# Trunk of state-space, attention and feed-forward layers over 512 tokens

A Trainium2 kernel in Tile, and a series of changes to it. Each change is traced through the code, then its result is given.

The kernel runs 512 tokens of width 1024 through a Mamba layer, a feed-forward layer, an attention layer and a second feed-forward layer. Most weights arrive by DMA in units of eight 128 by 128 blocks, are split into `hi` and `lo` parts in tiles of tag `w`, and are used in groups of three matmuls by `mm3` or `mm3_rows`. PSUM is shared by the tags `acc` (2 banks), `seg` (4) and `mi` (2); larger SBUF tiles share the 33 slots of `b4`. The second feed-forward layer forms most products by a seven-product scheme in `factors`, `rights` and `seven`. Tile derives the semaphores from the operands of each instruction and gives out the slots; in blocks under `manual_schedule` the code fixes the order of an engine.

## The inputs

The reference program's inputs, by name, type and shape:

~~~text
x: float32 [1, 512, 1024]
c: float32 [1, 1024]
mod_w: float32 [2, 1024, 6144]
mod_b: float32 [2, 6144]
norm_pre_mix: float32 [2, 1024]
norm_post_mix: float32 [2, 1024]
norm_pre_ffn: float32 [2, 1024]
norm_post_ffn: float32 [2, 1024]
ffn_w_in: float32 [2, 1024, 5632]
ffn_w_out: float32 [2, 2816, 1024]
ssm_w_in: float32 [1, 1024, 5152]
ssm_conv_w: float32 [1, 4, 3072]
ssm_conv_b: float32 [1, 3072]
ssm_dt_bias: float32 [1, 32]
ssm_a_log: float32 [1, 32]
ssm_d: float32 [1, 32]
ssm_norm: float32 [1, 2048]
ssm_w_out: float32 [1, 2048, 1024]
kv_norm: float32 [1024]
kv_mod_w: float32 [1024, 2048]
kv_mod_b: float32 [2048]
w_kv: float32 [1024, 1536]
cmp_pos_k: float32 [32, 64]
cmp_w1_k: float32 [2048, 256]
cmp_w2_k: float32 [256, 64]
cmp_pos_v: float32 [32, 64]
cmp_w1_v: float32 [2048, 256]
cmp_w2_v: float32 [256, 64]
nsa_w_q: float32 [1, 1024, 1072]
nsa_w_o: float32 [1, 1024, 1024]
~~~

## The kernel

This version passes the check below. Parts that the changes do not touch are left out, as marked.

~~~python
from contextlib import ExitStack
import numpy as np
import concourse.bass as bass
import concourse.tile as tile
from concourse import mybir
from concourse._compat import with_exitstack
F32 = mybir.dt.float32
F32R = mybir.dt.float32r
BF16 = mybir.dt.bfloat16
I32 = mybir.dt.int32
AF = mybir.ActivationFunctionType
OP = mybir.AluOpType
AX = mybir.AxisListType
P = 128
S = 512
D = 1024
DFF = 2816
KD = D // P
KF = DFF // P
DI = 2048
KI = DI // P
EPS = 1e-6
NEG = -1.0e30
N_ACC = 2
MODS_SSM = (0, 0, 0, 4, 8)
MODS_FFN = (3, 4)
MODS_BEHIND = (40, 41, 42)
PLAIN = 5
FULL = [slice(0, S)]
HALVES = [slice(0, S // 2), slice(S // 2, S)]
def run(steps):
    for _ in steps:
        pass
class Weights:
    def __init__(self, kern, dram, start=0):
        self.kern, self.dram = kern, dram
        self.unit, self.skip, self.left = start // 8, start % 8, 0
        self.queue = []
    def prefetch(self):
        self.queue.append(self.kern.split_unit(self.dram[self.unit]))
        self.unit += 1
    def next(self, count=1):
        if self.left == 0:
            if not self.queue:
                self.prefetch()
            self.hi, self.lo = self.queue.pop(0)
            self.left, self.skip = 8 - self.skip, 0
        i = 8 - self.left
        self.left -= count
        assert self.left >= 0
        return (self.hi[:, i * P:(i + count) * P], self.lo[:, i * P:(i + count) * P])
    def held(self):
        assert self.left == 0
        hi, lo = self.kern.split_unit(self.dram[self.unit], held=True)
        self.unit += 1
        return [(hi[:, i * P:(i + 1) * P], lo[:, i * P:(i + 1) * P]) for i in range(8)]
class Late:
    def __init__(self, kern):
        self.kern, self.flat, self.made = kern, [], {}
    def add(self, x):
        self.flat.append(x)
    def __len__(self):
        return len(self.flat)
    def __getitem__(self, k):
        if k not in self.made:
            m = self.kern.big(dt=F32R)
            self.kern.split(m[:, 0], m[:, 1], self.flat[k])
            self.made[k] = (m[:, 0], m[:, 1])
        return self.made[k]
class Kernel:
    def __init__(self, ctx, tc, a):
        self.tc, self.nc, self.a = tc, tc.nc, a
        pool = lambda name, bufs=1, **kw: ctx.enter_context(tc.tile_pool(name=name, bufs=bufs, **kw))
        self.const = pool("const")
        self.rawp = pool("rawp", 4)
        self.wp = pool("wp", 6)
        self.t2 = pool("t2", 8)
        self.b4 = pool("b4", 33)
        self.small = pool("small", 2)
        self.psum = pool("psum", 3, space=bass.MemoryType.PSUM)
        self.dram = pool("dram", 1, space=bass.MemoryType.DRAM)
    def acc(self):
        return self.psum.tile([P, 512], F32, name="acc", bufs=N_ACC)
    def seg(self):
        return self.psum.tile([P, 512], F32, name="seg", bufs=6 - N_ACC)
    def banks(self, n, i=0):
        if n == 2:
            return [self.acc(), self.acc()] if i == 0 else [self.seg(), self.seg()]
        return [self.acc() for _ in range(min(n, N_ACC))] + [self.seg() for _ in range(n - N_ACC)]
    def mi(self):
        return self.psum.tile([P, 512], F32, name="mi", bufs=2)
    def tmp(self, shape=(P, 512), dt=F32):
        return self.t2.tile(list(shape), dt, name="t2")
    def big(self, shape=(P, 2, 512), dt=F32):
        return self.b4.tile(list(shape), dt, name="b4")
    def split(self, hi, lo, src, bias=None):
        nc = self.nc
        if bias is None:
            nc.scalar.activation(hi, src, AF.Copy)
            nc.vector.tensor_tensor(out=lo, in0=src, in1=hi.bitcast(F32), op=OP.subtract)
        else:
            nc.scalar.activation(hi, src, AF.Identity, bias=bias)
            nc.vector.scalar_tensor_tensor(out=lo, in0=src, scalar=bias, in1=hi.bitcast(F32),
                                           op0=OP.add, op1=OP.subtract)
    def split_unit(self, dram, held=False):
        nc = self.nc
        raw = self.rawp.tile([P, 1024], F32, name="raw")
        nc.sync.dma_start(raw, dram)
        if held:
            hi, lo = self.big((P, 1024), F32R), self.big((P, 1024), F32R)
        else:
            hi, lo = (self.wp.tile([P, 1024], F32R, name="w") for _ in range(2))
        self.split(hi, lo, raw)
        return hi, lo
    def mm3(self, ps, wh, wl, xh, xl, start, stop, more=False):
        nc = self.nc
        nc.tensor.matmul(ps, wh, xh, start=start, stop=False, skip_group_check=more)
        nc.tensor.matmul(ps, wh, xl, start=False, stop=False, skip_group_check=more)
        nc.tensor.matmul(ps, wl, xh, start=False, stop=stop, skip_group_check=more)
    def linear(self, weights, x, ps=None):
        ps = self.acc() if ps is None else ps
        for k, (xh, xl) in enumerate(x):
            wh, wl = weights.next()
            self.mm3(ps, wh, wl, xh, xl, k == 0, k == len(x) - 1)
        return ps
    def product(self, ps, x, w, start):
        for k in range(4):
            ks = slice(k * P, (k + 1) * P)
            self.mm3(ps, w[:, 0, ks], w[:, 1, ks], x[k][0], x[k][1], start and k == 0, k == 3, more=True)
    def factors(self, h, x, ks):
        nc = self.nc
# ... lines 132 to 134 left out
        u = {}
        for name, k0, sl in (("11", 0, HALVES[0]), ("21", 0, HALVES[1]), ("22", 4, HALVES[1]), ("12", 4, HALVES[0])):
            u[name] = self.tmp((P, 2, 256))
            for k, (hi, lo) in enumerate(part(k0, sl)):
                nc.vector.tensor_tensor(out=u[name][:, k], in0=hi.bitcast(F32), in1=lo.bitcast(F32), op=OP.add)
        s1, s2, s3 = (self.tmp((P, 2, 256)) for _ in range(3))
        nc.vector.tensor_tensor(out=s1, in0=u["21"], in1=u["22"], op=OP.add)
        nc.vector.tensor_tensor(out=s2, in0=s1, in1=u["11"], op=OP.subtract)
        nc.vector.tensor_tensor(out=s3, in0=u["11"], in1=u["21"], op=OP.subtract)
        nc.gpsimd.tensor_tensor(out=u["12"], in0=u["12"], in1=s2, op=OP.subtract)
        def done(name, s):
            t = self.big((P, 2, 2, 256), F32R)
            self.split(t[:, 0], t[:, 1], s)
            x.setdefault(name, []).extend((t[:, 0, k], t[:, 1, k]) for k in range(2))
        done("s2", s2)
        done("s3", s3)
        done("s1", s1)
        yield
        done("s4", u["12"])
    def rights(self, dram, i):
        nc = self.nc
        xr, yr = (self.rawp.tile([P, 1024], F32, name="raw") for _ in range(2))
        nc.sync.dma_start(xr, dram[i])
        nc.sync.dma_start(yr, dram[i + 1])
        b11, b12, b21, b22 = xr[:, 0:512], xr[:, 512:1024], yr[:, 0:512], yr[:, 512:1024]
        t1, t2, t3, t4 = (self.st.tile([P, 512], F32, name="st") for _ in range(4))
        nc.gpsimd.tensor_tensor(out=t1, in0=b12, in1=b11, op=OP.subtract)
        nc.gpsimd.tensor_tensor(out=t2, in0=b22, in1=t1, op=OP.subtract)
        nc.gpsimd.tensor_tensor(out=t3, in0=b22, in1=b12, op=OP.subtract)
        nc.gpsimd.tensor_tensor(out=t4, in0=b21, in1=t2, op=OP.subtract)
        out = {}
        for name, src in (("b11", b11), ("b21", b21), ("t2", t2), ("t3", t3), ("t1", t1), ("b22", b22), ("t4", t4)):
            out[name] = (lambda src=src: self.split_half(src))
        return out
    def seven(self, dram, units, x, done, first):
        nc = self.nc
        late = None
        for i in list(units) + [None]:
            if i is not None:
                w = first if i == units[0] else self.rights(dram, i)
                one, two = self.acc(), self.seg()
                pa, pb = self.tmp(), self.tmp((P, 256))
                b1, b2, b3 = one[:, 0:256], two[:, 0:256], two[:, 256:512]
                self.product(b1, x["a11"], w["b11"](), True)
                nc.scalar.activation(pa[:, 0:256], b1, AF.Copy)
                self.product(b3, x["a12"], w["b21"](), True)
                nc.vector.tensor_tensor(out=pa[:, 0:256], in0=pa[:, 0:256], in1=b3, op=OP.add)
            if late is not None:
                j, lw, l1, l2, la, lb = late
                self.product(l1, x["s4"], lw["b22"](), False)
                self.product(l2, x["a22"], lw["t4"](), False)
                nc.vector.tensor_tensor(out=la[:, 256:512], in0=la[:, 256:512], in1=l2, op=OP.add)
                done(j, la, lb, l1)
                late = None
            if i is not None:
                self.product(b1, x["s2"], w["t2"](), False)
                nc.scalar.activation(pa[:, 256:512], b1, AF.Copy)
                self.product(b2, x["s3"], w["t3"](), True)
                self.product(b1, x["s1"], w["t1"](), False)
                nc.scalar.activation(pb, b1, AF.Copy)
                nc.vector.tensor_tensor(out=pb, in0=pb, in1=b2, op=OP.add)
                late = (i, w, b1, b2, pa, pb)
    def split_half(self, src):
        w = self.wp.tile([P, 2, 512], F32R, name="w")
        self.split(w[:, 0], w[:, 1], src)
        return w
    def linear_start(self, weights, x, count, parts):
        pss = self.banks(count)
        ws = [weights.held() for _ in range(count)]
        for sl in parts:
            for ps, w in zip(pss, ws):
                for k, (xh, xl) in enumerate(x):
                    self.mm3(ps[:, sl], w[k][0], w[k][1], xh[:, sl], xl[:, sl], k == 0, k == len(x) - 1)
        return pss
    def mod(self, n, behind=False):
        nc = self.nc
        raw = self.rawp.tile([P, 1024], F32, name="raw")
        nc.sync.dma_start(raw, self.a["mod"][n])
        i = nc.vector.scalar_tensor_tensor(out=raw, in0=raw, scalar=1.0, in1=self.cs, op0=OP.mult, op1=OP.mult,
                                           accum_out=self.modc[:, n:n + 1])
        if behind:
            self.tc.keep_in_program_order(i)
        nc.vector.tensor_tensor(out=self.modc[:, n:n + 1], in0=self.modc[:, n:n + 1],
                                in1=self.col("mod_b", n), op=OP.add)
    def mod_cols(self, first):
        return self.modc[:, first:first + KD]
    def col(self, name, i=0, n=1):
        o = VEC[name][0] + i
        return self.vec[:, o:o + n]
    def scale_cols(self, gain, mod0, plus):
        o = self.const.tile([P, KD], F32, name=f"sc_{gain[0]}_{gain[1]}")
        self.nc.vector.scalar_tensor_tensor(out=o, in0=self.mod_cols(mod0), scalar=float(plus),
                                            in1=self.col(gain[0], gain[1], KD), op0=OP.add, op1=OP.mult)
        return o
    def rsqrt(self, sums, n):
        nc = self.nc
        w = sums.shape[-1]
        v = self.small.tile([P, 4], F32, name="v")[:, 0:w]
        nc.vector.tensor_scalar(v, sums, -0.5 / n, -0.5 * EPS, op0=OP.mult, op1=OP.add)
        y0 = self.small.tile([P, 4], I32, name="y0")[:, 0:w]
        nc.vector.tensor_scalar(y0, v.bitcast(I32), -0.5, 519526879.0, op0=OP.mult, op1=OP.add)
        y = y0.bitcast(F32)
        t = self.small.tile([P, 4], F32, name="t")[:, 0:w]
        for i in range(3):
# ... lines 239 to 244 left out
            y2 = self.small.tile([P, 4], F32, name="y2")[:, 0:w]
            nc.vector.scalar_tensor_tensor(out=y2, in0=t, scalar=1.5, in1=y, op0=OP.add, op1=OP.mult)
            y = y2
        return y
    def rstd(self, sums, n):
        nc = self.nc
        ps = self.mi()
        for t in range(4):
            nc.tensor.matmul(ps[:, t:t + 1], sums[:, t * P:(t + 1) * P], self.ones[:, 0:1], start=True, stop=True)
        y = self.rsqrt(ps[:, 0:4], n)
        ps = self.mi()
        for t in range(4):
            nc.tensor.transpose(ps[:, t * P:(t + 1) * P], y[:, t:t + 1].to_broadcast([P, P]), self.ident)
        return ps
    def unit_rows(self, x, out):
        nc = self.nc
        n = len(x)
        s = self.small.tile([P, 4], F32, name="sx", bufs=4)[:, 0:n]
# ... lines 263 to 274 left out
    def turned(self, xn, k, count=1):
        ps = self.mi()
        n = len(xn)
        for j in range(count):
            for t in range(n):
                at = (j * n + t) * P
                self.nc.tensor.transpose(ps[:, at:at + P], xn[t][:, (k + j) * P:(k + j + 1) * P], self.ident)
        return [ps[:, j * n * P:(j + 1) * n * P] for j in range(count)]
    def modulate(self, h, src, scale, shift, k, sl):
        nc = self.nc
        u = self.tmp((P, sl.stop - sl.start))
        if k % 2:
            nc.vector.tensor_scalar(u, src, scale[:, k:k + 1], shift[:, k:k + 1], op0=OP.mult, op1=OP.add)
        else:
            nc.scalar.activation(u, src, AF.Identity, scale=scale[:, k:k + 1], bias=shift[:, k:k + 1])
        self.split(h[k][0][:, sl], h[k][1][:, sl], u)
    def rows(self, cols):
        nc = self.nc
        o = self.big((P, D))
        for i in range(2):
            ps = self.mi()
            for j in range(4):
                nc.tensor.transpose(ps[:, j * P:(j + 1) * P], cols[:, 4 * i + j:4 * i + j + 1].to_broadcast([P, P]),
                                    self.ident)
            nc.scalar.activation(o[:, i * 512:(i + 1) * 512], ps, AF.Copy)
        return o
    def pairs(self, n):
        out = []
        for _ in range(n):
            t = self.big(dt=F32R)
            out.append((t[:, 0], t[:, 1]))
        return out
    def mm3_rows(self, ps, x, t, wh, wl, start, stop):
        nc = self.nc
        ts = slice(t * P, (t + 1) * P)
        nc.tensor.matmul(ps, x[0][:, ts], wh, start=start, stop=False)
        nc.tensor.matmul(ps, x[0][:, ts], wl, start=False, stop=False)
        nc.tensor.matmul(ps, x[1][:, ts], wh, start=False, stop=stop)
    def project_out(self, dram, x, x_src, gain, x_dst, first=None, after=None, mods=(), held=()):
        nc = self.nc
        nk = len(x)
        row = self.rows(gain)
        sq = self.small.tile([P, 2, 4], F32, name="sq")
        yg = [None] * 4
        def evacuate(ps, t, c):
            junk = self.tmp()
            nc.scalar.activation(junk, ps, AF.Square, accum_out=sq[:, c, t:t + 1])
            if yg[t] is None:
                yg[t] = self.big((P, D))
            cs = slice(512 * c, 512 * c + 512)
            nc.vector.tensor_tensor(out=yg[t][:, cs], in0=ps, in1=row[:, cs], op=OP.mult)
        cols = [0, 1]
        if first is not None:
            cols = [1]
            weights = Weights(self, dram)
            pss = first
            for k in range(nk):
                wh, wl = weights.next(4)
                for t in range(4):
                    self.mm3_rows(pss[t], x[k], t, wh, wl, k == 0, k == nk - 1)
                if k < len(mods):
                    self.mod(mods[k])
            for t in range(4):
                evacuate(pss[t], t, 0)
        xin = self.load_x(x_src)
        held = list(held)
        for i in range(2):
            if first is not None:
                weights = Weights(self, dram, 4 * nk)
            elif i == 0:
                held += [self.split_unit(dram[k], held=True) for k in range(len(held), nk)]
            ts = [2 * i, 2 * i + 1]
            pss = self.banks(2, i) if first is not None else self.banks(4, i)
            apart = nk if held else 6
            kept = []
            for k in range(nk):
                for ci, c in enumerate(cols):
                    if held:
                        wh, wl = (w[:, 512 * c:512 * c + 512] for w in held[k])
                    else:
                        wh, wl = weights.next(4)
                    if k >= nk - apart:
                        kept.append((k, ci, wh, wl))
                        continue
                    for t in ts:
                        self.mm3_rows(pss[2 * ci + t - ts[0]], x[k], t, wh, wl, k == 0, k == nk - 1)
            for t in ts:
                for k, ci, wh, wl in kept:
                    self.mm3_rows(pss[2 * ci + t - ts[0]], x[k], t, wh, wl, k == 0, k == nk - 1)
                for ci, c in enumerate(cols):
                    evacuate(pss[2 * ci + t - ts[0]], t, c)
            for part in ([t] for t in ts) if after is None else [ts]:
                lo, hi = part[0], part[-1] + 1
                s = self.small.tile([P, 2], F32, name="s")[:, 0:hi - lo]
# ... lines 369 to 379 left out
    def constants(self, places, name):
        t = self.big((P, sum(n for _, n in places.values())))
        self.nc.sync.dma_start(t, self.a[name])
        return lambda key: t[:, places[key][0]:places[key][0] + places[key][1]]
    def load_x(self, src):
        out = []
        for t in range(4):
            out.append(self.big((P, D)))
            self.nc.sync.dma_start(out[t], src[t])
        return out
    def x_scratch(self, name):
        return self.dram.tile([4, P, D], F32, name=name)
    def run(self, out):
        nc = self.nc
        a = self.a
        self.vec = self.const.tile([P, NVEC], F32, name="vec")
        self.modc = self.const.tile([P, 112], F32, name="modc")
        self.ident = self.const.tile([P, P], F32, name="ident")
        self.identb = self.const.tile([P, P], BF16, name="identb")
        self.ones = self.const.tile([P, P], F32, name="ones")
        crow = self.rawp.tile([P, D], F32, name="raw")[0:1]
# ... lines 401 to 415 left out
        self.ffn(1, h, xc, out)
    def before(self, gain, mod0, keep=None):
        h, scales = [], []
        def after(xn, sl):
            if not h:
                h.extend(self.pairs(KD))
                scales.append(self.scale_cols(gain, mod0 + 8, 1.0))
            scale = scales[0]
            for k in range(0, KD, 2):
                src = self.turned(xn, k, 2)
                for j in range(2):
                    self.modulate(h, src[j], scale, self.mod_cols(mod0), k + j, sl)
                    if keep is not None:
                        self.nc.scalar.activation(keep[k + j][:, sl], src[j], AF.Copy)
        return h, after
    def ffn(self, i, h, x_src, x_dst):
        nc = self.nc
        win = Weights(self, self.a[f"ffn_in{i}"])
# ... lines 434 to 457 left out
    def ffn_seven(self, win, h, pss, x_src, x_dst):
# ... lines 459 to 461 left out
        def tile(f):
            if f % 2 == 0:
                flat.append(self.big())
            return flat[f // 2][:, f % 2]
        def start(f, pa, pb):
            s = self.tmp()
            nc.scalar.activation(s, pa, AF.Silu)
            m = tile(f)
            nc.vector.tensor_tensor(out=m, in0=s, in1=pb, op=OP.mult)
            mid.add(m)
        es = ExitStack()
        self.st = es.enter_context(self.tc.tile_pool(name="seven", bufs=5))
# ... lines 474 to 497 left out
        def done(i, a, b, b1):
            nc.scalar.activation(a, a, AF.Silu)
            m = tile(i // 2)
            nc.vector.tensor_tensor(out=m[:, 0:256], in0=a[:, 0:256], in1=b1, op=OP.mult)
            nc.vector.tensor_tensor(out=m[:, 256:512], in0=a[:, 256:512], in1=b, op=OP.mult)
            mid.add(m)
# ... lines 504 to 506 left out
        return self.project_out(self.a["ffn_out1"], mid, x_src, gain, x_dst, [self.seg() for _ in range(4)])
    def conv(self, ps, j):
        nc = self.nc
        t = self.tmp()
        nc.scalar.activation(t, ps, AF.Identity, scale=self.col("conv_w", 3 * 24 + j), bias=self.col("conv_b", j))
        for i in (1, 2, 3):
            nc.vector.scalar_tensor_tensor(out=t[:, i:S], in0=ps[:, 0:S - i], scalar=self.col("conv_w", (3 - i) * 24 + j),
                                           in1=t[:, i:S], op0=OP.mult, op1=OP.add)
        return t
    def steps(self, ps, c):
# ... lines 517 to 537 left out
        dt = self.keep.tile([P, 4, 32], F32, name="dt")
        nc.vector.scalar_tensor_tensor(out=dt.rearrange("p b h -> p (b h)"), in0=p, scalar=2.0, in1=m,
                                       op0=OP.mult, op1=OP.add)
        al = self.keep.tile([P, 32], F32, name="al")
# ... lines 542 to 559 left out
        self.nacs = self.keep.tile([P, 4, 32], F32, name="nacs")
        nc.vector.tensor_scalar(self.nacs, acs, -1.0, None, op0=OP.mult)
        self.tdt = self.keep.tile([P, 2, 32], F32, name="tdt")
# ... lines 563 to 567 left out
        for b in range(4):
            nc.tensor.transpose(pt[0:32, b * P:(b + 1) * P], acs[:, b], self.ident)
        at = self.tmp((32, 512))
        nc.scalar.activation(at, pt[0:32, :], AF.Copy)
        self.acsd = self.dram.tile([32, S], F32, name="acsd")
        nc.sync.dma_start(self.acsd, at)
        self.dt = dt
    def mamba(self, x, x_src, x_dst):
        nc = self.nc
        with ExitStack() as es:
            self.keep = es.enter_context(self.tc.tile_pool(name="ssm", bufs=1))
# ... lines 579 to 583 left out
            scale = self.const.tile([P, KD], F32, name="sc_first")
            pss = self.banks(6)
            for k in range(KD):
                self.mod(k)
                self.mod(8 + k)
                nc.vector.scalar_tensor_tensor(out=scale[:, k:k + 1], in0=self.modc[:, 8 + k:9 + k], scalar=1.0,
                                               in1=self.col("pre_mix", k), op0=OP.add, op1=OP.mult)
                self.modulate(h, self.turned(xn, k)[0], scale, self.mod_cols(0), k, FULL[0])
                for n in range(6):
                    wh, wl = w.next()
                    self.mm3(pss[n], wh, wl, h[k][0], h[k][1], k == 0, k == KD - 1)
            yn, xo = [], []
            def split_group(g):
                for u in yn[g]:
                    m = self.big(dt=F32R)
                    self.split(m[:, 0], m[:, 1], u)
                    xo.append((m[:, 0], m[:, 1]))
            mods = range(16, 24)
            for g in range(4):
                tiles = [16 + g, 20 + g] + [4 * g + j for j in range(4)]
                u = [self.big() for _ in range(3)]
                u = [u[i // 2][:, i % 2] for i in range(6)]
                zs = []
                if g == 0:
                    with self.tc.manual_schedule(engines={mybir.EngineType.Activation}):
                        w.prefetch()
                        w.prefetch()
                        steps = self.steps(pss[0], c)
                        next(steps)
                        next(steps)
                        ts = [self.conv(pss[i + 1], tiles[i]) for i in range(2)]
                        next(steps)
                        ts += [self.conv(pss[i + 1], tiles[i]) for i in range(2, 5)]
                        w.prefetch()
                        ts.append(self.conv(self.linear(w, h), tiles[5]))
                        for i in range(6):
                            nc.scalar.activation(u[i], ts[i], AF.Silu)
                        z = [self.big(), self.big()]
                        w.prefetch()
                        zs.append(self.gate(w, h, z[0][:, 0]))
                        w.prefetch()
                        run(steps)
                        zs.append(self.gate(w, h, z[0][:, 1], self.seg()))
                        zs.append(self.gate(w, h, z[1][:, 0], self.seg()))
                else:
                    for i in range(6):
                        nc.scalar.activation(u[i], self.conv(self.linear(w, h), tiles[i]), AF.Silu)
                for j in mods[MODS_SSM[g]:MODS_SSM[g + 1]]:
                    self.mod(j)
                yn.append(self.ssd(g, u[0], u[1], u[2:], w, h, c, zs))
                if g:
                    split_group(g - 1)
            split_group(3)
            gain = self.scale_cols(("post_mix", 0), 16, 0.0)
            h, after = self.before(("pre_ffn", 0), 24)
            self.project_out(self.a["ssm_out"], xo, x_src, gain, x_dst, self.banks(4), after, range(24, 40))
        return h
    def gate(self, w, h, out, ps=None):
        ps = self.linear(w, h, ps)
        self.nc.scalar.activation(out, ps, AF.Silu)
        return out
    def exponents(self, hd, c):
        nc = self.nc
        e = self.big((P, 768))
        nc.sync.dma_start(e[:, 0:512], self.acsd[hd:hd + 1, :].to_broadcast([P, 512]))
        v = e[:, 0:512].rearrange("p (k b l) -> p k b l", k=2, b=2)
        mask = c("mask_t")[:, None, :].to_broadcast([P, 2, P])
        nc.gpsimd.tensor_tensor(out=e[:, 512:768].rearrange("p (k l) -> p k l", k=2), in0=v[:, :, 1], in1=mask,
                                op=OP.add)
        nc.gpsimd.tensor_tensor(out=v[:, :, 0], in0=v[:, :, 0], in1=mask, op=OP.add)
        return e
    def ssd(self, g, bt, ct, xs, w, h, c, zs):
        nc = self.nc
        es = [self.exponents(8 * g + i, c) for i in range(2)]
        ea = self.big((P, 4, 256))
        for i in range(2):
            nc.sync.dma_start(ea[64 * i:64 * i + 64],
                              self.acsd[8 * g + i:8 * g + 8:2, 256:512][None].to_broadcast([64, 4, 256]))
        nc.scalar.activation(ea, ea, AF.Exp)
        cb = self.big((P, 768))
        ps = self.mi()
        for k in range(2):
            nc.tensor.matmul(ps[:, k * 256:(k + 1) * 256], bt[:, k * 256:k * 256 + P], ct[:, k * 256:(k + 1) * 256],
                             start=True, stop=True)
        nc.scalar.activation(cb[:, 0:512], ps, AF.Copy)
        ps = self.mi()
        for k in range(2):
            nc.tensor.matmul(ps[:, k * P:(k + 1) * P], bt[:, k * 256 + P:(k + 1) * 256],
                             ct[:, k * 256 + P:(k + 1) * 256], start=True, stop=True)
        for k in range(2):
            nc.tensor.transpose(ps[:, 256 + k * P:256 + (k + 1) * P], bt[:, k * P:(k + 1) * P], self.ident)
        nc.scalar.activation(cb[:, 512:768], ps[:, 0:256], AF.Copy)
        btok = self.tmp((P, 2, P))
        nc.vector.tensor_copy(out=btok.rearrange("p a b -> p (a b)"), in_=ps[:, 256:512])
        xd = [self.big((P, 2, 512)) for _ in range(2)]
        tx = self.big((P, 2, 512))
        for b in range(4):
            ps = self.mi()
            for j in range(4):
                nc.tensor.transpose(ps[:, j * P:(j + 1) * P], xs[j][:, b * P:(b + 1) * P], self.ident)
            v = ps.rearrange("p (h d) -> p h d", d=64)
            hs = slice(8 * g, 8 * g + 8)
            nc.vector.tensor_tensor(out=xd[b // 2][:, b % 2].rearrange("p (h d) -> p h d", d=64), in0=v,
                                    in1=self.dt[:, b, hs, None].to_broadcast([P, 8, 64]), op=OP.mult)
            if b < 2:
# ... lines 689 to 691 left out
        for b in range(2):
            nc.tensor.matmul(ps, btok[:, b], tx[:, b], start=b == 0, stop=b == 1)
        st = self.tmp()
        nc.scalar.activation(st, ps, AF.Copy)
        ssq = self.small.tile([P, 512], F32, name="ssq")
        out = []
        for j in range(4):
            mh = []
            now = es
            es = [self.exponents(8 * g + 2 * j + 2 + i, c) for i in range(2)] if j < 3 else []
            for i, m in enumerate(now):
                hd = 8 * g + 2 * j + i
                for at, n, b in ((0, 256, 0), (256, 256, 2), (512, 128, 1), (640, 128, 3)):
                    nc.scalar.activation(m[:, at:at + n], m[:, at:at + n], AF.Exp, bias=self.nacs[:, b, hd:hd + 1])
                nc.vector.tensor_tensor(out=m, in0=m, in1=cb, op=OP.mult)
                mh.append(m)
            py = self.mi()
            for k in range(2):
                for i in range(2):
                    hc = (2 * j + i) * 64
                    nc.tensor.matmul(py[64 * i:64 * i + 64, k * 256:(k + 1) * 256], xd[k][:, 0, hc:hc + 64],
                                     mh[i][:, k * 256:(k + 1) * 256], start=True, stop=False)
                for i in range(2):
                    hc = (2 * j + i) * 64
                    nc.tensor.matmul(py[64 * i:64 * i + 64, k * 256 + P:(k + 1) * 256], xd[k][:, 1, hc:hc + 64],
                                     mh[i][:, 512 + k * P:512 + (k + 1) * P], start=False, stop=True)
            pi = self.mi()
            nc.tensor.matmul(pi[:, 0:256], st[:, j * P:(j + 1) * P], ct[:, 256:512], start=True, stop=True)
            nc.vector.tensor_tensor(out=ea[:, j], in0=ea[:, j], in1=pi[:, 0:256], op=OP.mult)
            if j % 2 == 0:
                y2 = self.big()
            y = y2[:, j % 2]
            nc.vector.scalar_tensor_tensor(out=y, in0=xs[j], scalar=self.col("ssm_d", 4 * g + j), in1=py,
                                           op0=OP.mult, op1=OP.add)
            nc.vector.tensor_tensor(out=y[:, 256:512], in0=y[:, 256:512], in1=ea[:, j], op=OP.add)
            z = zs[j] if j < len(zs) else self.gate(w, h, self.tmp())
            nc.vector.tensor_tensor(out=y, in0=y, in1=z, op=OP.mult)
            sq = ssq if j == 0 else self.tmp()
            nc.scalar.activation(sq, y, AF.Square)
            if j:
                nc.vector.tensor_tensor(out=ssq, in0=ssq, in1=sq, op=OP.add)
            out.append(y)
        rs = self.rstd(ssq, 512)
        for j in range(4):
            nc.vector.scalar_tensor_tensor(out=out[j], in0=out[j], scalar=self.col("ssm_norm", 4 * g + j), in1=rs,
                                           op0=OP.mult, op1=OP.mult)
        return out
    def rope(self, ps, factor, flat, out):
        nc = self.nc
        nc.scalar.activation(flat, ps, AF.Copy, scale=factor)
        yield
        sw = self.tmp()
        nc.vector.stream_shuffle(out=sw, in_=flat, mask=ROT_SWAP)
        nc.gpsimd.tensor_tensor(out=sw, in0=sw, in1=self.sin, op=OP.mult)
        r = self.tmp()
        nc.vector.tensor_tensor(out=r, in0=flat, in1=self.cos, op=OP.mult)
        yield
        nc.vector.tensor_tensor(out=r, in0=r, in1=sw, op=OP.add)
        hl = self.big(dt=F32R)
        nc.scalar.activation(hl[:, 0], r, AF.Copy)
        yield
        nc.vector.tensor_tensor(out=hl[:, 1], in0=r, in1=hl[:, 0].bitcast(F32), op=OP.subtract)
        out(hl)
    def compress_in(self, ps, t, t2):
        nc = self.nc
        d = self.tmp((P, 2, 256))
        nc.scalar.activation(d, ps.rearrange("p (i two) -> p two i", two=2), AF.Copy)
        for i in range(2):
            for par in range(2):
                nc.sync.dma_start(t2[64 * par:64 * par + 64, 2 * t + i], d[64 * i:64 * i + 64, par])
    def compress_blocks(self, t2, which):
        nc = self.nc
        pe = self.col("pe_" + which, 0, 16)
        win = t2.rearrange("p h (c r) -> p r h c", r=8)
        out = []
        for g in range(2):
# ... lines 768 to 790 left out
    def nsa(self, came, x_src, x_dst):
        nc = self.nc
        hk, xt = came
        with ExitStack() as es:
            keep = self.keep = es.enter_context(self.tc.tile_pool(name="att", bufs=1))
            c = self.constants(CST_A, "cst_a")
            self.mask_q = keep.tile([P, P], BF16, name="mask_q")
# ... lines 798 to 802 left out
            w2 = keep.tile([P, 2, 192], F32, name="w2")
            nc.sync.dma_start(w2, self.a["cmp2"])
            kc = keep.tile([P, 4, 64], F32, name="kc")
# ... lines 806 to 815 left out
            for br in range(2):
                for t in range(2):
                    def spread(hl, br=br, t=t):
                        for i in range(2):
                            for part in range(2):
                                for half in range(2):
                                    nc.sync.dma_start(ks[2 * t + i][part][64 * half:64 * half + 64, br].bitcast(F32),
                                                      hl[64 * i:64 * i + 64, part].bitcast(F32))
# ... lines 824 to 848 left out
            gates = keep.tile([P, 4, 64], F32, name="gates")
# ... lines 850 to 854 left out
            def queries(t):
                if t % 2 == 0:
                    flats[t // 2] = self.big()
                ps = self.acc()
                for k, (xh, xl) in enumerate(h):
                    wh, wl = w.next()
                    self.mm3(ps, wh, wl, xh, xl, k == 0, k == KD - 1)
                    yield
                yield from self.rope(ps, 0.125, flats[t // 2][:, t % 2], lambda hl: qs.update({t: hl}))
# ... lines 864 to 894 left out
            def av(t, b):
                if b == order[0]:
                    pos[t] = self.acc()
                self.weigh(pos[t], p.pop((t, b)), vt, t, b, b == order[0])
                if b == order[-1]:
                    nc.tensor.matmul(pos[t], vc[:, t // 2, t % 2], pcs[t // 2], start=False, stop=True,
                                     skip_group_check=True)
                    m = self.big(dt=F32R)
                    self.split(m[:, 0], m[:, 1], pos.pop(t))
                    o.append((m[:, 0], m[:, 1]))
# ... lines 905 to 944 left out
    def compressed(self, flat, kc, gates, kv, c, o):
# ... lines 946 to 958 left out
        m = self.small.tile([P, 16], F32, name="cm")
# ... lines 960 to 965 left out
        d = self.small.tile([P, 4, 4], F32, name="cd")
# ... lines 967 to 977 left out
    def scores(self, q, ks, t, b):
        nc = self.nc
        n = (b + 1) * P
        bs = slice(b * P, n)
        both = b < 2
        nm = self.small.tile([P, 4], F32, name="nm", bufs=4)
        d = self.small.tile([P, 4], F32, name="d", bufs=4)
        if both:
            pt = self.big((P, 4, n))
            p = [pt[:, i] for i in range(4)]
        else:
            pt = [self.big((P, 2, n)) for _ in range(2)]
            p = [pt[i // 2][:, i % 2] for i in range(4)]
        for br in range(1 if both else 2):
            banks = [self.seg(), self.seg()]
            for n_pass, (x, y) in enumerate(((0, 0), (0, 1), (1, 0))):
                for i in range(2):
                    at = slice(64 * i, 64 * i + 64)
                    if both:
                        v, k = banks[i][:, 0:2 * n].rearrange("p (r k) -> p r k", r=2), ks[y][at, :, 0:n]
                    else:
                        v, k = banks[i][:, 0:n], ks[y][at, br, 0:n]
                    nc.tensor.matmul(v, q[at, x, bs], k, start=n_pass == 0, stop=False, skip_group_check=True)
            for i in range(2):
                for r in range(2 if both else 1):
                    nc.tensor.matmul(banks[i][:, (r + 1) * n - P:(r + 1) * n], self.identb, self.mask_q, start=False,
                                     stop=True, skip_group_check=True)
            for i in range(2):
                per = 2 if both else 1
                o = 2 * i + br
                nc.vector.tensor_reduce(nm[:, o:o + per], banks[i][:, 0:per * n].rearrange("p (r k) -> p r k", k=n),
                                        axis=AX.X, op=OP.max, negate=True)
                for r in range(per):
                    nc.scalar.activation(p[o + r], banks[i][:, r * n:(r + 1) * n], AF.Exp, bias=nm[:, o + r:o + r + 1],
                                         accum_out=d[:, o + r:o + r + 1])
        return {"p": p, "d": d}
    def normalise(self, unit, gates, t, b):
        nc = self.nc
        d = unit["d"]
        nc.vector.reciprocal(d, d)
        g = gates[:, b, 6 * t:6 * t + 6].rearrange("p (i r) -> p i r", r=3)[:, :, 1:3]
        nc.vector.tensor_tensor(out=d.rearrange("p (i r) -> p i r", r=2), in0=d.rearrange("p (i r) -> p i r", r=2),
                                in1=g, op=OP.mult)
        for i, p in enumerate(unit["p"]):
            nc.vector.tensor_scalar(p, p, d[:, i:i + 1], None, op0=OP.mult)
    def turn_over(self, unit, b, part):
# ... lines 1024 to 1030 left out
        out = []
        if b and part == 0 or b == 0 and part == 0:
            unit["wt"] = [self.big((P, 4, n))] if b < 2 else [self.big((P, 2, n)) for _ in range(2)]
        wt = unit["wt"]
# ... lines 1035 to 1047 left out
        return out
    def weigh(self, po, unit, vt, t, b, first):
        bs = slice(b * P, (b + 1) * P)
        kv = t // 2
        for r in range(2):
            for a in range(b + 1):
                for i in range(2):
                    self.nc.tensor.matmul(po[64 * i:64 * i + 64, bs],
                                          vt[a][:, r * 256 + kv * 64:r * 256 + kv * 64 + 64],
                                          unit["w"][2 * i + r][:, a * P:(a + 1) * P],
                                          start=first and r == 0 and a == 0, stop=True,
                                          skip_group_check=True)
@with_exitstack
def trunk(ctx, tc, a, out):
    Kernel(ctx, tc, a).run(out)
ROT_SWAP = list(range(8, 16)) + list(range(0, 8)) + list(range(16, 32))
def _places(items):
    at, o = {}, 0
    for name, n in items:
        at[name] = (o, n)
        o += n
    return at, o
VEC, NVEC = _places([("mod_b", 112), ("pre_mix", 16), ("post_mix", 16), ("pre_ffn", 16), ("post_ffn", 16),
                     ("kv_norm", 8), ("conv_w", 96), ("conv_b", 24), ("ssm_norm", 16), ("ssm_d", 16),
                     ("dt_bias", 1), ("pe_k", 16), ("pe_v", 16)])
CST_M, _ = _places([("tri", 128), ("mask_t", 128)])
CST_A, _ = _places([("mask_q", 128), ("add_pe", 128), ("cmp_add", 128), ("cmp_ok", 128)])
# ... lines 1075 to 1090 left out
def _cols(v):
    return np.ascontiguousarray(v).reshape(-1, P).T
def _blocks(w, order):
    k, n = w.shape
    b = w.reshape(k // P, P, n // P, P).transpose(0, 2, 1, 3)
    i = np.array(order)
    b = b[i[:, 0], i[:, 1]]
    return np.ascontiguousarray(b.reshape(-1, 8, P, P).transpose(0, 2, 1, 3)).reshape(-1, P, 8 * P)
def _plain(w, tiles=None):
    k, n = w.shape[0] // P, w.shape[1] // P
    return _blocks(w, [(i, j) for j in (range(n) if tiles is None else tiles) for i in range(k)])
def _halves(w):
    return _blocks(w, [(k, n) for c in range(2) for k in range(w.shape[0] // P) for n in range(4 * c, 4 * c + 4)])
def _rows(w, width):
    k, n = w.shape
    per = 1024 // n
    return np.ascontiguousarray(w.reshape(k // P // per, per, P, n).transpose(0, 2, 1, 3)).reshape(-1, P, 1024)
def prepare(i):
# ... lines 1109 to 1116 left out
    vec += [_cols(np.repeat(g["ssm_d"][0], 64)), np.tile(g["ssm_dt_bias"][0], 4)[:, None]]
# ... lines 1118 to 1123 left out
    w = np.concatenate([np.tile(dt, (1, 4)), z, xbc], 1)
# ... lines 1125 to 1149 left out
def kernel(**inputs):
    import concourse.bacc as bacc
    from concourse.bass_utils import run_bass_kernel_spmd
    arrays = {f"in_{k}_dram": v for k, v in prepare(inputs).items()}
    nc = bacc.Bacc("TRN2", target_bir_lowering=False, num_devices=1)
    a = {k[3:-5]: nc.dram_tensor(k, v.shape, F32, kind="ExternalInput").ap() for k, v in arrays.items()}
    out = nc.dram_tensor("out_0_dram", (4, P, D), F32, kind="ExternalOutput").ap()
    with tile.TileContext(nc) as tc:
        trunk(tc, a, out)
    r = run_bass_kernel_spmd(nc, [arrays], core_ids=[0])
    return np.asarray(r.results[0]["out_0_dram"]).reshape(1, S, D)
~~~

## The check

Each version is built for the chip and then run in the instruction-level simulator with its race detector on. The run must end, and the outputs must be finite and agree with the reference within bounds. A version can fail by a data race (a PSUM bank conflict among them), a semaphore race, a deadlock, NaN or inf, wrong values, a read of memory that it has not written, or a refusal by the build. The simulator fills memory that was never written with NaN and refuses most reads of bytes that still belong to an earlier tile. Tile gives a tile its slot at its first write; tiles of one tag take their slots in the order in which the code first writes them, while other ready work may be reordered; a deadlock over slots is found when the kernel is built.

## Change 1, to the kernel above

~~~diff
--- before.py
+++ after.py
@@ -706,15 +706,16 @@
                 nc.vector.tensor_tensor(out=m, in0=m, in1=cb, op=OP.mult)
                 mh.append(m)
             py = self.mi()
-            for k in range(2):
-                for i in range(2):
-                    hc = (2 * j + i) * 64
-                    nc.tensor.matmul(py[64 * i:64 * i + 64, k * 256:(k + 1) * 256], xd[k][:, 0, hc:hc + 64],
-                                     mh[i][:, k * 256:(k + 1) * 256], start=True, stop=False)
-                for i in range(2):
-                    hc = (2 * j + i) * 64
-                    nc.tensor.matmul(py[64 * i:64 * i + 64, k * 256 + P:(k + 1) * 256], xd[k][:, 1, hc:hc + 64],
-                                     mh[i][:, 512 + k * P:512 + (k + 1) * P], start=False, stop=True)
+            with self.tc.manual_schedule(engines={mybir.EngineType.PE}):
+                for k in range(2):
+                    for i in (1, 0):
+                        hc = (2 * j + i) * 64
+                        nc.tensor.matmul(py[64 * i:64 * i + 64, k * 256:(k + 1) * 256], xd[k][:, 0, hc:hc + 64],
+                                         mh[i][:, k * 256:(k + 1) * 256], start=True, stop=False)
+                    for i in (1, 0):
+                        hc = (2 * j + i) * 64
+                        nc.tensor.matmul(py[64 * i:64 * i + 64, k * 256 + P:(k + 1) * 256], xd[k][:, 1, hc:hc + 64],
+                                         mh[i][:, 512 + k * P:512 + (k + 1) * P], start=False, stop=True)
             pi = self.mi()
             nc.tensor.matmul(pi[:, 0:256], st[:, j * P:(j + 1) * P], ct[:, 256:512], start=True, stop=True)
             nc.vector.tensor_tensor(out=ea[:, j], in0=ea[:, j], in1=pi[:, 0:256], op=OP.mult)
~~~

The change places the `py` matmuls of `ssd` in a `manual_schedule` block for the PE engine and issues the `i = 1` half before the `i = 0` half in each pass. Two things are to be checked: whether each `start=False` matmul adds onto `py` columns whose written-bits its own half still holds, and whether the fixed PE order can wait for `mh` and `xd` without a cycle.

`py` is one bank. The `i = 1` matmuls write partitions 64 to 127 and the `i = 0` matmuls 0 to 63, so the halves share no 32-partition quadrant. For `k = 0` the `start=True` matmul sets the bits of columns 0 to 255 of its half, and the `start=False` matmul of that half adds to columns 128 to 255. Then `k = 1` issues its `start=True`. By the Trainium skill's page "PSUM — Partial Sum Buffer" this clears bits over the whole bank in the quadrants written, and leaves the data. Columns 0 to 255 receive no further matmul, and columns 384 to 511 are added where bits were just set. Either order of `i` gives each half this sequence.

The block fixes PE only. `mh` comes from DMAs and GpSimd additions in `exponents`, ACT exponentials and a Vector multiplication by `cb`; `cb` and `xd` come from PE work above the loop over `j`. None of them reads this `py`. From `j = 1` on, the earlier `mi` tenants were read by Vector in the turn before. Every wait of the eight matmuls points to earlier code.

Verdict: it passes the check.

Result: the version passed the check.

## Change 2, on top of change 1

~~~diff
--- before.py
+++ after.py
@@ -310,9 +310,9 @@
         nc.tensor.matmul(ps, x[0][:, ts], wh, start=start, stop=False)
         nc.tensor.matmul(ps, x[0][:, ts], wl, start=False, stop=False)
         nc.tensor.matmul(ps, x[1][:, ts], wh, start=False, stop=stop)
-    def project_out(self, dram, x, x_src, gain, x_dst, first=None, after=None, mods=(), held=()):
-        nc = self.nc
-        nk = len(x)
+    def project_out(self, dram, x, x_src, gain, x_dst, first=None, after=None, mods=(), held=(), nk=None, at=None):
+        nc = self.nc
+        nk = nk or len(x)
         row = self.rows(gain)
         sq = self.small.tile([P, 2, 4], F32, name="sq")
         yg = [None] * 4
@@ -330,6 +330,8 @@
             pss = first
             for k in range(nk):
                 wh, wl = weights.next(4)
+                if at is not None and k in at:
+                    at[k]()
                 for t in range(4):
                     self.mm3_rows(pss[t], x[k], t, wh, wl, k == 0, k == nk - 1)
                 if k < len(mods):
@@ -592,9 +594,9 @@
                 for n in range(6):
                     wh, wl = w.next()
                     self.mm3(pss[n], wh, wl, h[k][0], h[k][1], k == 0, k == KD - 1)
-            yn, xo = [], []
-            def split_group(g):
-                for u in yn[g]:
+            yn, xo, ends = [], [], []
+            def split_two(g, i):
+                for u in yn[g][2 * i:2 * i + 2]:
                     m = self.big(dt=F32R)
                     self.split(m[:, 0], m[:, 1], u)
                     xo.append((m[:, 0], m[:, 1]))
@@ -627,16 +629,24 @@
                         zs.append(self.gate(w, h, z[1][:, 0], self.seg()))
                 else:
                     for i in range(6):
-                        nc.scalar.activation(u[i], self.conv(self.linear(w, h), tiles[i]), AF.Silu)
+                        ps = self.linear(w, h, self.seg())
+                        if i == 0:
+                            ends.pop()()
+                        nc.scalar.activation(u[i], self.conv(ps, tiles[i]), AF.Silu)
+                        if i > 3:
+                            split_two(g - 1, i - 4)
                 for j in mods[MODS_SSM[g]:MODS_SSM[g + 1]]:
                     self.mod(j)
-                yn.append(self.ssd(g, u[0], u[1], u[2:], w, h, c, zs))
-                if g:
-                    split_group(g - 1)
-            split_group(3)
+                out, end = self.ssd(g, u[0], u[1], u[2:], w, h, c, zs, 2 if g < 3 else 0)
+                yn.append(out)
+                ends.append(end)
+            def last():
+                split_two(3, 0)
+                split_two(3, 1)
             gain = self.scale_cols(("post_mix", 0), 16, 0.0)
             h, after = self.before(("pre_ffn", 0), 24)
-            self.project_out(self.a["ssm_out"], xo, x_src, gain, x_dst, self.banks(4), after, range(24, 40))
+            self.project_out(self.a["ssm_out"], xo, x_src, gain, x_dst, self.banks(4), after, range(24, 40), nk=KI,
+                             at={2: ends.pop(), 6: last})
         return h
     def gate(self, w, h, out, ps=None):
         ps = self.linear(w, h, ps)
@@ -652,7 +662,7 @@
                                 op=OP.add)
         nc.gpsimd.tensor_tensor(out=v[:, :, 0], in0=v[:, :, 0], in1=mask, op=OP.add)
         return e
-    def ssd(self, g, bt, ct, xs, w, h, c, zs):
+    def ssd(self, g, bt, ct, xs, w, h, c, zs, ahead):
         nc = self.nc
         es = [self.exponents(8 * g + i, c) for i in range(2)]
         ea = self.big((P, 4, 256))
@@ -699,6 +709,11 @@
             mh = []
             now = es
             es = [self.exponents(8 * g + 2 * j + 2 + i, c) for i in range(2)] if j < 3 else []
+            if j == 3:
+                if not zs[j:]:
+                    w.prefetch()
+                for _ in range(ahead):
+                    w.prefetch()
             for i, m in enumerate(now):
                 hd = 8 * g + 2 * j + i
                 for at, n, b in ((0, 256, 0), (256, 256, 2), (512, 128, 1), (640, 128, 3)):
@@ -732,11 +747,12 @@
             if j:
                 nc.vector.tensor_tensor(out=ssq, in0=ssq, in1=sq, op=OP.add)
             out.append(y)
-        rs = self.rstd(ssq, 512)
-        for j in range(4):
-            nc.vector.scalar_tensor_tensor(out=out[j], in0=out[j], scalar=self.col("ssm_norm", 4 * g + j), in1=rs,
-                                           op0=OP.mult, op1=OP.mult)
-        return out
+        def end():
+            rs = self.rstd(ssq, 512)
+            for j in range(4):
+                nc.vector.scalar_tensor_tensor(out=out[j], in0=out[j], scalar=self.col("ssm_norm", 4 * g + j), in1=rs,
+                                               op0=OP.mult, op1=OP.mult)
+        return out, end
     def rope(self, ps, factor, flat, out):
         nc = self.nc
         nc.scalar.activation(flat, ps, AF.Copy, scale=factor)
@@ -999,10 +1015,12 @@
                     else:
                         v, k = banks[i][:, 0:n], ks[y][at, br, 0:n]
                     nc.tensor.matmul(v, q[at, x, bs], k, start=n_pass == 0, stop=False, skip_group_check=True)
-            for i in range(2):
-                for r in range(2 if both else 1):
-                    nc.tensor.matmul(banks[i][:, (r + 1) * n - P:(r + 1) * n], self.identb, self.mask_q, start=False,
-                                     stop=True, skip_group_check=True)
+            for r in range(2 if both else 1):
+                for s in range(2):
+                    for i in range(2):
+                        at = slice(64 * (i ^ s), 64 * (i ^ s) + 64)
+                        nc.tensor.matmul(banks[i][:, (r + 1) * n - P:(r + 1) * n], self.identb[at], self.mask_q[at],
+                                         start=False, stop=s == 1, skip_group_check=True)
             for i in range(2):
                 per = 2 if both else 1
                 o = 2 * i + br
~~~

The change defers each group's `rstd` scaling and splitting into later work, adds weight prefetches at `j == 3`, and divides each mask matmul in `scores` into two 64-row matmuls. Two things are to be checked: whether the prefetched units can all obtain `raw` and `w` slots without a cycle, and whether both row halves of `identb` and `mask_q` accumulate in each bank without overlapping writes.

At `j == 3` the slice `zs[j:]` is empty, so one unit is prefetched, plus two where `g < 3`. A unit takes one of four `raw` and two of six `w` slots. Groups 1 and 2 come there with an empty queue, so three units fit. Group 0 has one unit left over, and its fourth waits for the gate that pops the first; that gate, and the work before it, first write no `raw` or `w` tile and may pass the waiting split.

In `scores`, `identb[at]` is 64 rows by 128 columns, so each mask matmul writes all 128 partitions. For one `r` the order is `banks[0]` from rows 0 to 63, `banks[1]` from rows 64 to 127, `banks[0]` from rows 64 to 127, `banks[1]` from rows 0 to 63. The first and third write the same 128 columns from different row tiles, with only PE program order between them. The array runs such tiles concurrently, and the Trainium skill's page "PSUM — Partial Sum Buffer" makes it an error for them to write one bank and quadrant unordered. The two writes of `banks[0]` race.

Verdict: it fails with a data race.

Result: the version failed with a data race.

~~~text
PsumBankConflict: PSUM bank conflict (core 0): PE WRITE(seg_7652) and the earlier PE WRITE(seg_7652) both use PSUM bank 4, partitions 0-31, and nothing orders them: the earlier instruction is PE instruction #4085 and engine PE is only synchronized with PE instructions through #4078. PSUM collision: two Tensor Engine matmuls from different row tiles (stationary operands at SBUF partitions 0 and 64, tiling mode 64x128) write the same PSUM bank quadrant (partitions 0-127 and 0-127) without ordering. The PE array runs different row tiles of one tiling mode concurrently; on trn2 this is NRT error 1004 (PSUM_COLLISION) at 4 or more fp32 columns per matmul and silently wrong sums at 1-2 columns. Order the two with a semaphore wait, or put them on different banks. (neuron-cc's scheduler fences such pairs, in a pass concourse does not run; Tile serializes the accesses to each PSUM bank.)
[cut]
~~~

## Change 3, to the kernel above

~~~diff
--- before.py
+++ after.py
@@ -138,10 +138,10 @@
             for k, (hi, lo) in enumerate(part(k0, sl)):
                 nc.vector.tensor_tensor(out=u[name][:, k], in0=hi.bitcast(F32), in1=lo.bitcast(F32), op=OP.add)
         s1, s2, s3 = (self.tmp((P, 2, 256)) for _ in range(3))
-        nc.vector.tensor_tensor(out=s1, in0=u["21"], in1=u["22"], op=OP.add)
-        nc.vector.tensor_tensor(out=s2, in0=s1, in1=u["11"], op=OP.subtract)
+        nc.vector.tensor_tensor(out=s1, in0=u["22"], in1=u["21"], op=OP.subtract)
+        nc.vector.scalar_tensor_tensor(out=s2, in0=s1, scalar=-1.0, in1=u["11"], op0=OP.mult, op1=OP.subtract)
         nc.vector.tensor_tensor(out=s3, in0=u["11"], in1=u["21"], op=OP.subtract)
-        nc.gpsimd.tensor_tensor(out=u["12"], in0=u["12"], in1=s2, op=OP.subtract)
+        nc.vector.scalar_tensor_tensor(out=u["12"], in0=u["12"], scalar=-1.0, in1=s2, op0=OP.mult, op1=OP.subtract)
         def done(name, s):
             t = self.big((P, 2, 2, 256), F32R)
             self.split(t[:, 0], t[:, 1], s)
@@ -154,14 +154,15 @@
     def rights(self, dram, i):
         nc = self.nc
         xr, yr = (self.rawp.tile([P, 1024], F32, name="raw") for _ in range(2))
+        t2, t3, t4 = (self.st.tile([P, 512], F32, name="st") for _ in range(3))
         nc.sync.dma_start(xr, dram[i])
         nc.sync.dma_start(yr, dram[i + 1])
-        b11, b12, b21, b22 = xr[:, 0:512], xr[:, 512:1024], yr[:, 0:512], yr[:, 512:1024]
-        t1, t2, t3, t4 = (self.st.tile([P, 512], F32, name="st") for _ in range(4))
-        nc.gpsimd.tensor_tensor(out=t1, in0=b12, in1=b11, op=OP.subtract)
-        nc.gpsimd.tensor_tensor(out=t2, in0=b22, in1=t1, op=OP.subtract)
-        nc.gpsimd.tensor_tensor(out=t3, in0=b22, in1=b12, op=OP.subtract)
-        nc.gpsimd.tensor_tensor(out=t4, in0=b21, in1=t2, op=OP.subtract)
+        nc.sync.dma_start(t3, dram[i][:, 512:1024])
+        nc.gpsimd.dma_start(xr[:, 512:1024], dram[i][:, 0:512], accum_op=OP.add)
+        nc.gpsimd.dma_start(t3, dram[i + 1][:, 512:1024], accum_op=OP.add)
+        b11, t1, b21, b22 = xr[:, 0:512], xr[:, 512:1024], yr[:, 0:512], yr[:, 512:1024]
+        nc.gpsimd.tensor_tensor(out=t2, in0=b22, in1=t1, op=OP.add)
+        nc.gpsimd.tensor_tensor(out=t4, in0=b21, in1=t2, op=OP.add)
         out = {}
         for name, src in (("b11", b11), ("b21", b21), ("t2", t2), ("t3", t3), ("t1", t1), ("b22", b22), ("t4", t4)):
             out[name] = (lambda src=src: self.split_half(src))
~~~

The change rewrites the sums in `factors` and `rights` with other signs and forms `t1` and `t3` by accumulating DMAs. Two things are to be checked: whether the products of `s1` to `s4` with `t1` to `t4` still combine in `seven` to the required quarters for the weights as stored, and whether each accumulating DMA starts after the plain load of its destination has landed.

The diff leaves `prepare` alone, so b11 to b22 are stored as for the kernel above. `factors` now makes s1 = a22 - a21, s2 = a21 - a22 - a11, s3 = a11 - a21 and s4 = a11 + a22 - a12 - a21. `rights` makes t1 = b11 + b12, t2 = t1 + b22, t3 = b12 + b22 and t4 = b21 + t2.

In `seven`, `l1` collects a11·b11 + s2·t2 + s1·t1 + s4·b22, which reduces to -(a11·b12 + a12·b22). `pb` reduces to -(a21·b12 + a22·b22). With the old factors both sums are positive. The halves of `pa` remain a11·b11 + a12·b21 and a21·b11 + a22·b21.

`xr` and `t3` are filled by `nc.sync` loads, and each GpSimd accumulating DMA writes a tile already loaded above it. Tile tracks that write after write and makes the second wait for the first to land, so t1 and t3 are the sums as written.

`done` multiplies the Silu of `a` by `b1` and by `b`. Every `mid` tile made there has the opposite sign, and `project_out` carries it into `out`.

Verdict: it gives wrong values.

Result: the version gave wrong values.

~~~text
output 0 (1, 512, 1024): relative error 7.861e-01 (under 2e-2 is asked for); farthest at (0, 463, 224): -4.509635925292969 for 3.8575868606567383
~~~

## Change 4, on top of change 1

~~~diff
--- before.py
+++ after.py
@@ -310,9 +310,9 @@
         nc.tensor.matmul(ps, x[0][:, ts], wh, start=start, stop=False)
         nc.tensor.matmul(ps, x[0][:, ts], wl, start=False, stop=False)
         nc.tensor.matmul(ps, x[1][:, ts], wh, start=False, stop=stop)
-    def project_out(self, dram, x, x_src, gain, x_dst, first=None, after=None, mods=(), held=()):
-        nc = self.nc
-        nk = len(x)
+    def project_out(self, dram, x, x_src, gain, x_dst, first=None, after=None, mods=(), held=(), nk=None, at=None):
+        nc = self.nc
+        nk = nk or len(x)
         row = self.rows(gain)
         sq = self.small.tile([P, 2, 4], F32, name="sq")
         yg = [None] * 4
@@ -330,6 +330,8 @@
             pss = first
             for k in range(nk):
                 wh, wl = weights.next(4)
+                if at is not None and k in at:
+                    at[k]()
                 for t in range(4):
                     self.mm3_rows(pss[t], x[k], t, wh, wl, k == 0, k == nk - 1)
                 if k < len(mods):
@@ -592,9 +594,9 @@
                 for n in range(6):
                     wh, wl = w.next()
                     self.mm3(pss[n], wh, wl, h[k][0], h[k][1], k == 0, k == KD - 1)
-            yn, xo = [], []
-            def split_group(g):
-                for u in yn[g]:
+            yn, xo, ends = [], [], []
+            def split_two(g, i):
+                for u in yn[g][2 * i:2 * i + 2]:
                     m = self.big(dt=F32R)
                     self.split(m[:, 0], m[:, 1], u)
                     xo.append((m[:, 0], m[:, 1]))
@@ -627,16 +629,24 @@
                         zs.append(self.gate(w, h, z[1][:, 0], self.seg()))
                 else:
                     for i in range(6):
-                        nc.scalar.activation(u[i], self.conv(self.linear(w, h), tiles[i]), AF.Silu)
+                        ps = self.linear(w, h, self.seg())
+                        if i == 0:
+                            ends.pop()()
+                        nc.scalar.activation(u[i], self.conv(ps, tiles[i]), AF.Silu)
+                        if i > 3:
+                            split_two(g - 1, i - 4)
                 for j in mods[MODS_SSM[g]:MODS_SSM[g + 1]]:
                     self.mod(j)
-                yn.append(self.ssd(g, u[0], u[1], u[2:], w, h, c, zs))
-                if g:
-                    split_group(g - 1)
-            split_group(3)
+                out, end = self.ssd(g, u[0], u[1], u[2:], w, h, c, zs, 2 if g < 3 else 0)
+                yn.append(out)
+                ends.append(end)
+            def last():
+                split_two(3, 0)
+                split_two(3, 1)
             gain = self.scale_cols(("post_mix", 0), 16, 0.0)
             h, after = self.before(("pre_ffn", 0), 24)
-            self.project_out(self.a["ssm_out"], xo, x_src, gain, x_dst, self.banks(4), after, range(24, 40))
+            self.project_out(self.a["ssm_out"], xo, x_src, gain, x_dst, self.banks(4), after, range(24, 40), nk=KI,
+                             at={2: ends.pop(), 6: last})
         return h
     def gate(self, w, h, out, ps=None):
         ps = self.linear(w, h, ps)
@@ -652,7 +662,7 @@
                                 op=OP.add)
         nc.gpsimd.tensor_tensor(out=v[:, :, 0], in0=v[:, :, 0], in1=mask, op=OP.add)
         return e
-    def ssd(self, g, bt, ct, xs, w, h, c, zs):
+    def ssd(self, g, bt, ct, xs, w, h, c, zs, ahead):
         nc = self.nc
         es = [self.exponents(8 * g + i, c) for i in range(2)]
         ea = self.big((P, 4, 256))
@@ -732,11 +742,12 @@
             if j:
                 nc.vector.tensor_tensor(out=ssq, in0=ssq, in1=sq, op=OP.add)
             out.append(y)
-        rs = self.rstd(ssq, 512)
-        for j in range(4):
-            nc.vector.scalar_tensor_tensor(out=out[j], in0=out[j], scalar=self.col("ssm_norm", 4 * g + j), in1=rs,
-                                           op0=OP.mult, op1=OP.mult)
-        return out
+        def end():
+            rs = self.rstd(ssq, 512)
+            for j in range(4):
+                nc.vector.scalar_tensor_tensor(out=out[j], in0=out[j], scalar=self.col("ssm_norm", 4 * g + j), in1=rs,
+                                               op0=OP.mult, op1=OP.mult)
+        return out, end
     def rope(self, ps, factor, flat, out):
         nc = self.nc
         nc.scalar.activation(flat, ps, AF.Copy, scale=factor)
~~~

The change returns each group's `rstd` scaling from `ssd` as `end`, runs it and `split_two` inside the next group or `project_out`, and moves those groups' convolution inputs to `seg` banks. Two things are to be checked: whether every `xo` entry is appended, from scaled rows, before `project_out` reads it, and whether the `b4` and `ssq` tiles held longer leave an order of slots without deadlock.

Groups 1 to 3 call `split_two(g - 1, i - 4)` at `i` of 4 and 5, two entries each, so `xo` holds 12 when `project_out` begins. The previous group's `end` is popped and run at `i == 0`; the splits read the tiles it scales in place, so Tile orders them behind it. `nk=KI` makes the loop 16 long although `len(x)` is 12. The call at `k` of 2 scales group 3, and `last` at 6 appends entries 12 to 15, ahead of the read of `x[12]`.

`ssq` has two slots, and `end` reads one before the next `ssd` writes another. `b4` fills up in `ssd` of group 3: 12 `xo` tiles, eight pairs of `h`, one tile behind `c`, `self.cs`, three of `u`, `ea`, `cb` and two `xd` make 29. At `j` of 1, four exponent tiles and one `y2` would make 34, one more than the pool's size; at `j` of 2, with one tile of `u` done, they make 33. The second `y2` is first written after `py`, whose matmuls were the last readers of two exponent tiles. The last exponent tile made at `j` of 1 waits for a reader later in the code, the `py` matmuls of that turn; these need nothing that waits for its slot, so they can pass it, and there is no cycle.

Verdict: it passes the check.

Result: the version passed the check.

## Change 5, on top of change 4

~~~diff
--- before.py
+++ after.py
@@ -709,6 +709,11 @@
             mh = []
             now = es
             es = [self.exponents(8 * g + 2 * j + 2 + i, c) for i in range(2)] if j < 3 else []
+            if j == 3:
+                if not zs[j:]:
+                    w.prefetch()
+                for _ in range(ahead):
+                    w.prefetch()
             for i, m in enumerate(now):
                 hd = 8 * g + 2 * j + i
                 for at, n, b in ((0, 256, 0), (256, 256, 2), (512, 128, 1), (640, 128, 3)):
@@ -1000,8 +1005,10 @@
         else:
             pt = [self.big((P, 2, n)) for _ in range(2)]
             p = [pt[i // 2][:, i % 2] for i in range(4)]
+        todo = []
         for br in range(1 if both else 2):
             banks = [self.seg(), self.seg()]
+            todo.append(banks)
             for n_pass, (x, y) in enumerate(((0, 0), (0, 1), (1, 0))):
                 for i in range(2):
                     at = slice(64 * i, 64 * i + 64)
~~~

The change adds weight prefetches in `ssd` at `j == 3` and collects the `banks` of `scores` in a list, `todo`. Two things are to be checked: whether the prefetched units, with any already in `queue`, can obtain `raw` and `w` slots without waiting on work that waits on them, and whether the `seg` tiles listed in `todo` are still released after their last read.

A unit takes one of four `raw` slots until its split, and two of six `w` slots until the 24 matmuls of one `linear`. Group 0 reaches `j == 3` with one unit queued, from five prefetches and four pops. `zs[3:]` is empty, so three units join: eight `w` tiles for six slots. The fourth split waits for the gate at `j == 3`, which pops the first unit. That gate, and the exponentials and `py` matmuls above it, first write no `raw` or `w` tile, so they can pass the waiting split; the `manual_schedule` there binds PE only. Groups 1 and 2 arrive with an empty queue and add three units, six slots, freed by earlier matmuls. Group 3 adds one, which its own gate pops.

`todo.append(banks)` keeps Python references, and no line reads `todo`. The mask matmuls, the `tensor_reduce` and the exponentials stay inside `for br`. Tile makes a tile's release from its accessors, the last of which is the `activation` reading `banks[i]`. The `seg` slots return at the same reads as in the version it starts from.

Verdict: it passes the check.

Result: the version passed the check.

## Change 6, on top of change 4

~~~diff
--- before.py
+++ after.py
@@ -709,6 +709,11 @@
             mh = []
             now = es
             es = [self.exponents(8 * g + 2 * j + 2 + i, c) for i in range(2)] if j < 3 else []
+            if j == 3:
+                if not zs[j:]:
+                    w.prefetch()
+                for _ in range(ahead):
+                    w.prefetch()
             for i, m in enumerate(now):
                 hd = 8 * g + 2 * j + i
                 for at, n, b in ((0, 256, 0), (256, 256, 2), (512, 128, 1), (640, 128, 3)):
@@ -1000,8 +1005,10 @@
         else:
             pt = [self.big((P, 2, n)) for _ in range(2)]
             p = [pt[i // 2][:, i % 2] for i in range(4)]
+        todo = []
         for br in range(1 if both else 2):
             banks = [self.seg(), self.seg()]
+            todo.append(banks)
             for n_pass, (x, y) in enumerate(((0, 0), (0, 1), (1, 0))):
                 for i in range(2):
                     at = slice(64 * i, 64 * i + 64)
@@ -1010,10 +1017,12 @@
                     else:
                         v, k = banks[i][:, 0:n], ks[y][at, br, 0:n]
                     nc.tensor.matmul(v, q[at, x, bs], k, start=n_pass == 0, stop=False, skip_group_check=True)
+        for banks in todo:
             for i in range(2):
                 for r in range(2 if both else 1):
                     nc.tensor.matmul(banks[i][:, (r + 1) * n - P:(r + 1) * n], self.identb, self.mask_q, start=False,
                                      stop=True, skip_group_check=True)
+        for br, banks in enumerate(todo):
             for i in range(2):
                 per = 2 if both else 1
                 o = 2 * i + br
~~~

The change adds weight prefetches in `ssd` at `j == 3` and makes `scores` issue all branches' score matmuls, then all mask matmuls, then the reductions and exponentials. Two things are to be checked: whether all `seg` banks that one `scores` call holds in `todo` can be live together, and whether the prefetched units can obtain `raw` and `w` slots without a cycle.

For `b < 2` the loop makes one pair of `seg` tiles, and for larger `b` two pairs. `todo` holds at most four tiles, and the tag has `6 - N_ACC` = 4 slots. The matmuls that fill them read `q`, `ks`, `identb` and `mask_q`, none of which comes from these banks, so all of them can fill before the first `tensor_reduce`. No other printed line from `rope` to `weigh` takes a `seg` tile. A later call waits for exponentials that stand earlier in the code. Each `start=True` clears bits in its own bank only, so the delayed mask matmuls still add to set columns. `enumerate(todo)` returns each pair with its `br`, and `o = 2 * i + br` keeps its meaning.

A weight unit takes one of four `raw` and two of six `w` slots. At `j == 3` groups 1 and 2 have an empty queue and add three units, exactly six `w` slots; group 3 adds one. Group 0 has one unit queued and adds three. The fourth waits for the gate that pops the first. That gate and the exponentials before it first write no `raw` or `w` tile, so they pass the waiting split.

Verdict: it passes the check.

Result: the version passed the check.
